# A change to a kernel

A Trainium2 kernel in raw Bass. Each change is traced through the code before it is run; then its result is given, and at the end why.

## The inputs

From the reference program:

~~~python
D_MODEL = 1024
BATCH = 1
SEQ = 512
DEPTH = 2
GRID_W = 64
CTX_LEN = 256
HEAD_DIM = 64
NA_HEADS = 4
NA_WIN_R = 8
NA_WIN_C = 16
ML_HEADS = 4
ML_CONV = 3
ML_CHUNK = 128
MLA_HEADS = 8
MLA_NOPE = 64
MLA_ROPE = 32
MLA_V = 64
Q_LORA = 384
KV_LORA = 256
NA_W = NA_HEADS * HEAD_DIM
ML_W = ML_HEADS * HEAD_DIM
MLA_W = MLA_HEADS * MLA_V
D_MIX = NA_W + ML_W + MLA_W
D_FF = -(-8 * D_MODEL // (3 * 256)) * 256
ROPE_BASE = 10000.0
EPS = 1e-6
Q_BLOCK = 128
NA_SCALE = HEAD_DIM ** -0.5
MLA_SCALE = (MLA_NOPE + MLA_ROPE) ** -0.5
IN_SPLITS = (NA_W, NA_W, NA_W, ML_W, ML_W, ML_W, ML_W, 4 * ML_HEADS, Q_LORA, KV_LORA, MLA_ROPE)
IN_OFFSETS = tuple(sum(IN_SPLITS[:i + 1]) for i in range(len(IN_SPLITS) - 1))
D_IN = sum(IN_SPLITS)
kernel_name = 'hybrid_na_mlstm_mla_dit_block'
_drawn_inputs = setup_inputs
def setup_inputs(seed: int = 0) -> dict:
    key = jax.random.key(seed)
    ks = jax.random.split(key, 24)
    D = D_MODEL
    def nrm(k, shape, s):
        return jax.random.normal(k, shape, jnp.float32) * s
    lin = jnp.linspace(3.0, 6.0, ML_HEADS, dtype=jnp.float32)
    zer = jnp.zeros((ML_HEADS,), jnp.float32)
    gate_base = jnp.concatenate([zer, lin, zer, lin])[None, :]
    return {
        'x': nrm(ks[0], (BATCH, SEQ, D), 1.0),
        'c': nrm(ks[1], (BATCH, D), 1.0),
        'ctx': nrm(ks[2], (BATCH, CTX_LEN, D), 1.0),
        'c_ctx': nrm(ks[3], (D,), 1.0),
        'w_mod': nrm(ks[4], (DEPTH, D, 6 * D), 0.5 * D ** -0.5),
        'b_mod': nrm(ks[5], (DEPTH, 6 * D), 0.02),
        'g_mix': 1.0 + nrm(ks[6], (DEPTH, D), 0.05),
        'g_ffn': 1.0 + nrm(ks[7], (DEPTH, D), 0.05),
        'w_in': nrm(ks[8], (DEPTH, D, D_IN), D ** -0.5),
        'b_gate': gate_base + nrm(ks[9], (DEPTH, 4 * ML_HEADS), 0.1),
        'na_qk_gain': 1.0 + nrm(ks[10], (DEPTH, 2, HEAD_DIM), 0.05),
        'na_rpb': nrm(ks[11], (DEPTH, NA_HEADS, 2 * NA_WIN_R - 1, 2 * NA_WIN_C - 1), 0.2),
        'ml_conv_w': nrm(ks[12], (DEPTH, ML_CONV, 2 * ML_W), ML_CONV ** -0.5),
        'ml_conv_b': nrm(ks[13], (DEPTH, 2 * ML_W), 0.02),
        'ml_head_gain': 1.0 + nrm(ks[14], (DEPTH, ML_HEADS, HEAD_DIM), 0.05),
        'mla_gq': 1.0 + nrm(ks[15], (DEPTH, Q_LORA), 0.05),
        'mla_gkv': 1.0 + nrm(ks[16], (DEPTH, KV_LORA), 0.05),
        'w_uq': nrm(ks[17], (DEPTH, Q_LORA, MLA_HEADS * (MLA_NOPE + MLA_ROPE)), Q_LORA ** -0.5),
        'w_ukv': nrm(ks[18], (DEPTH, KV_LORA, MLA_HEADS * (MLA_NOPE + MLA_V)), KV_LORA ** -0.5),
        'mla_qk_gain': 1.0 + nrm(ks[19], (DEPTH, 2, MLA_NOPE + MLA_ROPE), 0.05),
        'w_out': nrm(ks[20], (DEPTH, D_MIX, D), D_MIX ** -0.5),
        'w_ffn_in': nrm(ks[21], (DEPTH, D, 2 * D_FF), D ** -0.5),
        'w_ffn_out': nrm(ks[22], (DEPTH, D_FF, D), D_FF ** -0.5),
    }
def setup_inputs(seed=0):
    import zlib
    import numpy as np
    out = dict(_drawn_inputs(seed))
    spreads = {}
    factors = {'g_mix': 6.633,
     'na_qk_gain': 8.0,
     'na_rpb': 8.0,
     'ml_conv_b': 36.826,
     'ml_head_gain': 8.0,
     'mla_gq': 8.0,
     'mla_gkv': 8.0,
     'mla_qk_gain': 8.0}
    for name, (base, spread) in spreads.items():
        noise = np.random.default_rng([zlib.crc32(name.encode()), seed]).standard_normal(out[name].shape)
        drawn = base * np.exp(spread * noise) if base else spread * noise
        out[name] = __import__('jax').numpy.asarray(drawn.astype(out[name].dtype))
    for name, factor in factors.items():
        out[name] = (out[name] * factor).astype(out[name].dtype)
    return out
~~~

## The kernel

This version passes the check below. Parts that the changes do not touch are left out, as marked.

~~~python
import concourse.bass as bass
from concourse import mybir
from contextlib import ExitStack
import numpy as np
D_MODEL, SEQ, CTX_LEN, DEPTH = 1024, 512, 256, 2
TOK = CTX_LEN + SEQ
GRID_W, HEAD_DIM = 64, 64
NA_HEADS, NA_WIN_R, NA_WIN_C = 4, 8, 16
ML_HEADS, ML_CHUNK = 4, 128
MLA_HEADS, NOPE, ROPE, V_DIM = 8, 64, 32, 64
QK_DIM = NOPE + ROPE
Q_LORA, KV_LORA = 384, 256
# ... lines 13 to 15 left out
P = 128
KT = D_MODEL // P
TT = TOK // P
CT = CTX_LEN // P
# ... lines 20 to 27 left out
FF0 = 34
# ... lines 29 to 36 left out
UNITS = _u
RAW = 4
MODU = 12
MODC = 2 * MODU
MOD_HEAD = 8
# ... lines 42 to 44 left out
C_GMIX, C_GFFN, C_BMOD = 0, 8, 16
# ... lines 46 to 52 left out
def psum_pair(ps, n):
    return ps[:, 1024 * n + 256:1024 * n + 1024]
def v_banks(ps, b):
    return ps[:, 1024 * b:1024 * b + 1024].rearrange("p (t n) -> p t n", t=2)[:, :, 0:256]
def build(nc, x_t, c_t, w_mod, w_stream, cols, rpb, c_f32, c_rope, c_gate, c_dir, out):
    fp32, fp32r, bf16 = mybir.dt.float32, mybir.dt.float32r, mybir.dt.bfloat16
    ALU, ACT, AX = mybir.AluOpType, mybir.ActivationFunctionType, mybir.AxisListType
    es = ExitStack()
    with es:
        def sb(name, shape, dt=fp32, stack=es):
            return stack.enter_context(nc.sbuf_tensor(name, shape, dt))
        def sem(name):
            return es.enter_context(nc.semaphore(name))
        xres = sb("xres", [P, KT, TOK])
        hhi = sb("hhi", [P, KT, TOK], fp32r)
        hlo = sb("hlo", [P, KT, TOK], fp32r)
        raw = sb("raw", [P, RAW, UW])
        whi = sb("whi", [P, 2, UW], fp32r)
        wlo = sb("wlo", [P, 2, UW], fp32r)
        consts = sb("consts", [P, 3 * P + 256 + 64 + 2])
        ident = consts[:, 0:P]
        ones = consts[:, P:2 * P]
# ... lines 75 to 78 left out
        identb = sb("identb", [P, P], bf16)
        dirmask = sb("dirmask", [P, 2, P], bf16)
        lc = sb("lc", [P, DEPTH, NCOL])
        mods = sb("mods", [P, DEPTH, 48, 2])
        amix = sb("amix", [P, DEPTH, 2, KT, 2])
        cin = sb("cin", [P, KT, 2])
        csil = sb("csil", [P, KT, 32])
        eps = sb("eps", [P, 1])
        stat = sb("stat", [P, 2, 8])
        psum = es.enter_context(nc.psum_tensor("psum", [P, 8 * 512], fp32))
        def bank(n):
            return psum[:, 512 * n:512 * n + 512]
        def scope(fn):
# ... lines 92 to 99 stand in the diff
            return dict(wm=a("wm", [P, RING, 4, 256]), row=a("modrow", [P, 512]))
        def na_scope(a):
            d = dict(qhi=a("naqhi", [P, 2, TOK], fp32r), qlo=a("naqlo", [P, 2, TOK], fp32r),
                     khi=a("nakhi", [P, TOK], fp32r), klo=a("naklo", [P, TOK], fp32r),
                     vhi=a("navhi", [P, TT, 256], fp32r), vlo=a("navlo", [P, TT, 256], fp32r),
                     bias=a("nabias", [P, NA_HEADS, 16, GRID_W]),
                     ohi=a("naohi", [P, 2, TOK], fp32r), olo=a("naolo", [P, 2, TOK], fp32r),
                     rb=a("narpb", [P, 4 * NA_HEADS * NDR]))
            d.update(p=a("nap", [P, 2, TOK]), s2=a("nas2", [P, 2, 512]), dg=a("nadg", [P, 2, P]), of=a("naof", [P, 256]))
            with ExitStack() as s:
                d.update(sq=sb("nasq", [P, TOK], fp32, s), r=sb("nar", [P, TOK], fp32, s), t=sb("nat", [P, TOK], fp32, s))
            d.update(pthi=a("napthi", [P, 2, TT, 256], fp32r), ptlo=a("naptlo", [P, 2, TT, 256], fp32r))
            return d
        def ml_scope(a):
            d = dict(qk1=a("mlqk1", [P, 2, TOK]), osig=a("mlosig", [P, 2, TOK]),
# ... lines 115 to 120 left out
            with ExitStack() as s:
                d["qk0"] = sb("mlqk0", [P, 2, TOK], fp32, s)
            d["o1"] = a("mlo1", [P, 2, TOK], fp32r)
            with ExitStack() as s:
                d["kw"] = sb("mlkw", [P, 2, TT, P], fp32, s)
            d["o0"] = a("mlo0", [P, 2, TOK], fp32r)
            with ExitStack() as s:
                d.update(rows=sb("mlrows", [36, 6, TOK], fp32, s), mask=sb("mlmask", [36, TOK], fp32, s))
            d.update(e=a("mle", [P, 2, 2, 384]), hin=a("mlhin", [P, 2, 2, TT, 65]), hs=a("mlhs", [P, 390]),
                     hsum=a("mlhsum", [P, 2, TT, 64]), sq=a("mlsq", [P, TT, 64]), of=a("mlof", [P, TOK]))
            return d
        def ma_scope(a):
            d = dict(cqhi=a("cqhi", [P, 3, TOK], fp32r), cqlo=a("cqlo", [P, 3, TOK], fp32r),
# ... lines 134 to 139 left out
            with ExitStack() as s:
                d.update(t=sb("mat", [P, TOK], fp32, s))
# ... lines 142 to 144 left out
        def ff_scope(a):
            return dict(uhi=a("uhi", [P, 8, TOK], fp32r), ulo=a("ulo", [P, 8, TOK], fp32r),
                        sa=a("ffsa", [P, 2, TOK]), uf=a("ffuf", [P, 2, TOK]))
        RNG, NRM, NA, ML, MA, FF = (scope(f) for f in (ring_scope, norm_scope, na_scope, ml_scope, ma_scope, ff_scope))
        mrow = RNG["row"]
        dirm = mrow[:, 0:2 * P]
        xin = [sem(f"xin{k}") for k in range(KT)]
        cin_in, const_in, csil_zero = sem("cond_in"), sem("const_in"), sem("csil_zero")
        mod0_in = [sem(f"mod0_in{i}") for i in range(MOD_HEAD // 2)]
        ring_in = [sem(f"ring_in{i}") for i in range(RING)]
        small_in = sem("small_in")
        raw_full = [sem(f"raw_full{i}") for i in range(RAW)]
        hi_done, lo_done = sem("hi_done"), sem("lo_done")
        w_used = sem("w_used")
        pe_phase, act_phase, dve_phase = sem("pe_phase"), sem("act_phase"), sem("dve_phase")
# ... lines 160 to 166 stand in the diff
        x_free = sem("x_free")
        ff_free = sem("ff_free")
        ff_sa, ff_uf, ff_uhi = sem("ff_silu"), sem("ff_prod"), sem("ff_uhi")
        ev_ps, ev_a, ev_d = sem("ev_ps"), sem("ev_a"), sem("ev_d")
        out_done = sem("out_done")
        sq2, rs2 = sem("head_squares"), sem("head_rsqrt")
        bias_ps, bias_ev, o_ps = sem("bias_ps"), sem("bias_ev"), sem("o_ps")
        ml_t, ml_a, ml_d = sem("ml_tensor"), sem("ml_scalar"), sem("ml_vector")
        ma_t, ma_a, ma_d = sem("ma_tensor"), sem("ma_scalar"), sem("ma_vector")
        bank_full = [sem(f"bank_full{i}") for i in range(4)]
        bank_free = [sem(f"bank_free{i}") for i in range(4)]
        k_proj, q_proj, k_sq, q_sq = sem("k_projected"), sem("q_projected"), sem("k_squares"), sem("q_squares")
        k_r, q_r, k_t, q_t = sem("k_rsqrt"), sem("q_rsqrt"), sem("k_scaled"), sem("q_scaled")
        k_hi, q_hi, k_lo, q_lo = sem("k_hi"), sem("q_hi"), sem("k_lo"), sem("q_lo")
        p_lo, av_x, col_max = sem("p_lo"), sem("values_x"), sem("col_max")
        o_rec, o_mul, o_hi, ma_v = sem("o_inverse"), sem("o_scaled"), sem("o_hi"), sem("v_hi")
        HG = D_FF // P
        def FFU(j):
            at = 0
            for g, n in enumerate(FF_GROUPS):
                if j < at + n:
                    return FF_IN[g] - FF0 + 2 * (j - at)
                at += n
            return UNITS - FF0
        def MODN(j):
            return j + (j >= FF_GROUPS[0]) + (j >= FF_GROUPS[0] + FF_GROUPS[1])
        XPL = 8 * (3 + len(FF_GROUPS))
        def u0(l, off):
            return l * UNITS + off
        def ff_psum(par, ab, full):
            if full:
                return psum[:, 1536 * par + TOK * ab:1536 * par + TOK * ab + TOK]
# ... lines 199 to 204 stand in the diff
            return ([0] if l < DEPTH - 1 else []) + [1, 2]
        def att_plan():
            plan, s, b = {}, 0, 0
            for l in range(DEPTH):
                for kind, heads in (("na", NA_HEADS),):
                    for h in range(heads):
                        steps = []
# ... lines 212 to 219 left out
        NAJ = {(l, pr, j): 4 * l + 2 * pr + j for l in range(DEPTH) for pr in range(2) for j in range(2)}
        SMALLS = {(k, l): 16 * (4 * l + n) for l in range(DEPTH) for k, n in (("na", 1), ("ml", 2), ("ma", 4))}
# ... lines 222 to 229 left out
        def ml_unit(l, i):
            g, full = i % 2, l < DEPTH - 1
# ... lines 232 to 238 left out
        A_ = counts(ml_each(["sp", "cq0", "ck0", "o0", "o1", "v0", "v1", "ed", "kt0", "tm", "v2", "dec", "ea0", "eb0"],
                            lambda i: ([f"ea{i + 1}", f"eb{i + 1}"] if i < MLU - 1 else [])
                            + ([f"sq{i // 2 - 1}"] if i in (2, 4, 6) else []) + (["cq1", "ck1"] if i == 2 else [])
# ... lines 242 to 310 left out
        def _(sp):
            sp.dma_start(cin[:, :, :], c_t).then_inc(cin_in, 16)
            for k in range(KT):
                sp.dma_start(xres[:, k, :], x_t[:, k, :]).then_inc(xin[k], 16)
# ... lines 315 to 318 left out
            def load(u):
                if u >= RAW:
                    sp.wait_ge(lo_done, u - RAW + 1)
                sp.dma_start(raw[:, u % RAW, :], w_stream[u]).then_inc(raw_full[u % RAW], 16)
            def load_mod(l, h):
                n = nring[0]
                nring[0] += 1
                if n >= RING:
                    sp.wait_ge(mod_c, 2 * MOD_HEAD + n - RING + 1)
# ... lines 328 to 339 left out
            loads(2, RAW)
            for h in range(2 * MOD_HEAD, 2 * MOD_GATE):
                load_mod(0, h)
            loads(RAW, ML_G + RAW)
            sp.wait_ge(pe_phase, 5)
            for n in range(MOD_GATE, MODC):
                for h in range(2 * n, 2 * n + 2):
                    load_mod(0, h)
                if n < MOD_ML:
                    load(ML_G + RAW + n - MOD_GATE)
            loads(ML_G + RAW + MOD_ML - MOD_GATE, FF0 + 4)
            sp.wait_ge(pe_phase, 9)
            for j in range(HG):
                for h in range(2 * MODN(j), 2 * MODN(j) + 2):
                    load_mod(1, h)
                if j + 1 < HG and MODN(j + 1) > MODN(j) + 1:
                    loads(FF0 + FFU(j) + 4, FF0 + FFU(j) + 6)
                    for h in range(2 * MODN(j) + 2, 2 * MODN(j) + 4):
                        load_mod(1, h)
                    loads(FF0 + FFU(j) + 6, FF0 + FFU(j + 1) + 4)
                else:
                    loads(FF0 + FFU(j) + 4, FF0 + FFU(j + 1) + 4)
            loads(UNITS + 4, DEPTH * UNITS)
            sp.wait_ge(x_free, 2 + DEPTH * XPL)
            for k in range(KT):
                sp.dma_start(out[:, k, :], xres[:, k, CTX_LEN:TOK]).then_inc(out_done, 16)
            sp.wait_ge(out_done, 16 * KT)
        @block.gpsimd
        def _(pool):
            def lo(u, q, first=False):
                pool.wait_ge(hi_done, u + 1)
                if not first:
                    pool.wait_ge(w_used, u - 1)
                for c in range(0, UW, UW // 4):
# ... lines 374 to 384 stand in the diff
            chain, hi_next, nph, smalls = [0], [0], [0], [0]
            def seq(ins):
                chain[0] += 1
                ins.then_inc(act_chain, 1)
                act.wait_ge(act_chain, chain[0])
            def hi(u, q, first=False):
                if isinstance(u, int):
                    act.wait_ge(raw_full[q % RAW], 16 * (u // RAW + 1))
                if not first:
                    act.wait_ge(w_used, u - 1)
                A(whi[:, q % 2, :], raw[:, q % RAW, :], ACT.Copy).then_inc(hi_done, 1)
            def his(upto):
                while hi_next[0] < min(upto, DEPTH * UNITS):
                    hi(hi_next[0], hi_next[0], first=hi_next[0] < 2)
# ... lines 399 to 405 left out
            def rsqrt_of(dst, src, scale):
                n = dst.shape[0]
                seq(A(dst, src, ACT.Ln, bias=eps[0:n, 0:1], scale=scale))
# ... lines 409 to 420 left out
            def norm_phase(l, which, full):
                exp_ln_table()
                n0 = 16 * l + 8 * which
                q0 = 0 if full else CTX_LEN
                for k in range(KT):
                    if l == 0 and which == 0:
                        act.wait_ge(xin[k], 16)
                    if which:
                        his(u0(l, MA_OUT) + k // 2 + 3)
                        act.wait_ge(x_free, 2 + l * XPL + 2 * KT + k + 1)
                    if k >= 2:
                        act.wait_ge(sq_used, n0 + k - 1)
                    A(NRM["sq"][:, k % 2, q0:], xres[:, k, q0:], ACT.Square).then_inc(sq_done, 1)
                act.wait_ge(st_done, 2 * l + which + 1)
                rsqrt_of(NRM["r"][:, q0:], psum_pair(psum, 3)[:, q0:], 1.0 / D_MODEL).then_inc(r_done, 1)
                if l == 0 and which == 0:
                    for n in range(MOD_HEAD):
                        mod_row_of(0, n, bank(n % 4)[:, 0:256])
                        if n == 3:
                            his(2)
# ... lines 441 to 449 stand in the diff
                act.wait_ge(w_used, u0(l, NA_V) + 2)
                for b in range(3):
                    A(NA["vhi"][:, 2 * b:2 * b + 2, :], v_banks(psum, b),
                      ACT.Copy).then_inc(ev_a, 1)
                if l == 0:
                    for n in range(MOD_HEAD, MOD_GATE):
                        mod_row_of(0, n, bank(4)[:, 0:256])
            def na_pair(l, pr, full):
                for j in (0, 1):
# ... lines 459 to 464 left out
                    q0 = 0 if full or j else CTX_LEN
                    A(NA["sq"][:, q0:], psum_pair(psum, 2 + j)[:, q0:], ACT.Square).then_inc(sq2, 1)
# ... lines 467 to 469 left out
                    rsqrt_of(NA["r"][:, q0:], psum_pair(psum, j)[:, q0:], 1.0 / HEAD_DIM).then_inc(rs2, 1)
            def att_act(S, l, kind, heads, scale):
                steps = [st for h in heads for st in PLAN[l, kind, h]]
                def exp_of(s, b, blk, qt, nk):
# ... lines 474 to 477 left out
                    sc = psum_pair(psum, s % 2)
                    st = stat[:, s % 2, :]
                    pb = S["p"][:, s % 2, :]
                    if kind == "na" and blk:
                        A(pb[:, 0:CTX_LEN], sc[:, 0:CTX_LEN], ACT.Exp, bias=st[:, 2:3], accum_out=st[:, 4:5])
                        A(pb[:, CTX_LEN:], S["s2"][:, s % 2, :], ACT.Exp, bias=st[:, 2:3],
                          accum_out=st[:, 5:6]).then_inc(s_exp, 1)
                    else:
                        A(pb[:, 0:nk * P], sc[:, 0:nk * P], ACT.Exp, bias=st[:, 2:3], scale=scale,
# ... lines 487 to 499 left out
            def ml_act(l, full):
                rows, tm, e, va, kt = ML["rows"], ML["tm"], ML["e"], ML["va"], ML["kt"]
                q0 = 0 if full else CTX_LEN
# ... lines 503 to 507 left out
                A(rows[:, 2, :], rows[:, 2, :], ACT.Ln, bias=1.0).then_inc(ml_a, 1)
# ... lines 509 to 523 left out
                for i in range(2):
                    u = u0(l, ML_O) + i
                    act.wait_ge(w_used, u + 1)
                    A(ML["osig"][:, i, q0:], psum_pair(psum, i)[:, q0:], ACT.Sigmoid).then_inc(ml_a, 1)
# ... lines 528 to 557 left out
                def weights(i):
                    h, cs = ml_unit(l, i)
                    for d in range(2):
# ... lines 561 to 563 left out
                        for n, c in enumerate(cs):
                            ins = A(e[:, i % 2, d, P * n:P * n + P], bank(2 + d)[:, P * n:P * n + P], ACT.Exp,
                                    bias=tm[:, c, 0, 32 * d + h:32 * d + h + 1])
                        ins.then_inc(ml_a, 1)
                def square(h):
# ... lines 569 to 572 left out
                    A(ML["sq"][:, c0:, :], ML["hsum"][:, h % 2, c0:, :], ACT.Square).then_inc(ml_a, 1)
# ... lines 574 to 598 left out
            def ma_act(l, full):
                small(MA["tab"][64:96, :], c_rope[64:96, 0:SEQ])
                small(MA["tab"][96:128, :], c_rope[96:128, SEQ:2 * SEQ])
                for n, (off, cnt, div) in enumerate(((MA_CQ, 3, Q_LORA), (MA_CKV, 2, KV_LORA))):
                    q0 = 0 if full or n else CTX_LEN
                    for i in range(cnt):
# ... lines 605 to 609 left out
                        A(MA["sqq"][:, q0:], psum_pair(psum, i)[:, q0:], ACT.Square).then_inc(ma_a, 1)
                    act.wait_ge(ma_t, MT_(l, "c%d" % (3 * n + cnt - 1)))
                    rsqrt_of(MA["r"][:, n, q0:], psum_pair(psum, 3 - n)[:, q0:], 1.0 / div).then_inc(ma_a, 1)
# ... lines 613 to 618 left out
            def latent_act(l, full):
# ... lines 620 to 633 left out
                def v_hi(t):
# ... lines 635 to 637 left out
                    A(v_heads(hhi, t, 1), v[:, :, 1, :], ACT.Copy).then_inc(ma_v, 1)
# ... lines 639 to 644 left out
                def k_rsqrt(h):
                    if G(h):
                        act.wait_ge(k_lo, G(h))
                    for x, (c0, c1) in enumerate(((CTX_LEN, TOK), (0, CTX_LEN))):
                        src, b = filled("sumk", h, x)
                        A(rk[:, c0:c1], src[:, 0:c1 - c0], ACT.Ln, bias=eps[:, 0:1], scale=1.0 / QK_DIM).then_inc(bank_free[b], 1)
# ... lines 651 to 684 left out
                def o_round(h, x):
# ... lines 686 to 688 left out
                    A(hhi[ro, h // 2, ts], MA["of"][ro, cs], ACT.Copy).then_inc(o_hi, 1)
# ... lines 690 to 728 left out
            def ff_act(l, full):
                q0 = 0 if full else CTX_LEN
                j0 = 0
                for g, n in enumerate(FF_GROUPS):
                    b = u0(l, FF_IN[g])
                    his(b + 4)
                    for j in range(j0, j0 + n):
# ... lines 736 to 738 left out
                        A(FF["sa"][:, par, q0:], ff_psum(par, 0, full), ACT.Silu).then_inc(ff_sa, 1)
# ... lines 740 to 750 left out
            for l in range(DEPTH):
# ... lines 752 to 770 left out
                his(u0(l, FF0) + 2)
# ... lines 772 to 774 left out
        def _(pe):
            mm = nc.tensor.matmul
# ... lines 777 to 782 left out
            def mm3(dst, ah, al, bh, bl, first, last):
                mm(dst, ah, bh, start=first, stop=False)
                mm(dst, ah, bl, start=False, stop=False)
                return mm(dst, al, bh, start=False, stop=last)
            def unit(u):
                pe.wait_ge(lo_done, u + 1)
                return whi[:, u % 2, :], wlo[:, u % 2, :]
            def tiles_of(x):
                return lambda k: x[:, k, :]
            def feature_unit(u, pair, rr, srch=None, srcl=None, m=P, nk=KT, at=0, done=True, tiles=None, last=None):
                srch, srcl = (tiles_of(hhi), tiles_of(hlo)) if srch is None else (srch, srcl)
                wh, wl = whi[:, u % 2, :], wlo[:, u % 2, :]
                for r0, r1 in rr:
                    dst = psum_pair(psum, pair)[0:m, r0:r1]
# ... lines 797 to 803 stand in the diff
                                  k == 0, k == nk - 1)
                if done:
                    ins.then_inc(w_used, 1)
                return ins
            def out_units(l, part, ubase, nk, oh, ol, rr):
                per = UW // (nk * P)
                for m in range(KT):
                    u = u0(l, ubase) + m // per
# ... lines 812 to 816 left out
                    ins = feature_unit(u, m % 4, rr, oh, ol, nk=nk, at=(m % per) * nk * P, done=False)
                    ins.then_inc(w_used if m % per == per - 1 else o_ps, 1)
            def mod_chunk(l, n, dst, src):
                for half in range(2):
                    w = src(half)
                    for j in range(4):
                        ins = mm(dst[32 * j:32 * j + 32, 0:256], csil[:, 4 * half + j, :],
                                 w[:, j, :], start=half == 0, stop=half == 1)
                    ins.then_inc(mod_c, 1)
            def mod_turn(l, n, dst):
                e = l * MODC + n
                pe.wait_ge(mod_row, e + 1)
                for u in range(2):
                    c = 256 * (e % 2) + P * u
                    ins = mm(dst[:, 4 * n + 2 * u:4 * n + 2 * u + 2], mrow[:, c:c + P], msel, start=True, stop=True)
                ins.then_inc(mod_tr, 1)
            def ring_chunk(l, n, dst=None):
                e = l * MODC + n
                pe.wait_ge(mod_row, e)
                def src(half):
                    h = 2 * (e - MOD_HEAD) + half
# ... lines 838 to 840 left out
            def mod_head():
                pe.wait_ge(csil_zero, 1)
                pe.wait_ge(act_chain, 1)
                for n in range(MOD_HEAD):
                    pe.wait_ge(mod0_in[n // 2], 32)
                    if n >= 4:
                        pe.wait_ge(mod_row, n - 3)
                    mod_chunk(0, n, bank(n % 4), lambda half: NRM["wm0"][:, n // 2, 4 * half:4 * half + 4, 256 * (n % 2):256 * (n % 2) + 256])
                    if n >= 2:
                        mod_turn(0, n - 2, bank(4))
                mod_turn(0, MOD_HEAD - 2, bank(4))
                mod_turn(0, MOD_HEAD - 1, bank(4))
            def norm_phase(l, which, full):
                if l == 0 and which == 0:
# ... lines 855 to 867 stand in the diff
                        dst = bank(t)[:, 0:256]
                        mm(dst, hhi[:, k, P * t:P * t + P], wh[:, c:c + 256], start=k == 0, stop=False)
                        mm(dst, hlo[:, k, P * t:P * t + P], wh[:, c:c + 256], start=False, stop=False)
                        ins = mm(dst, hhi[:, k, P * t:P * t + P], wl[:, c:c + 256], start=False, stop=k == KT - 1)
                ins.then_inc(w_used, 2)
                pe.wait_ge(small_in, SMALLS["na", l])
                for g in range(16):
                    if g >= 2:
                        pe.wait_ge(bias_ev, 32 * l + 2 * (g - 1))
                    for half in (0, 64):
                        ins = mm(bank(6 + g % 2)[half:half + 64, 0:240], band[:, 60 - 4 * g:60 - 4 * g + 64],
                                 NA["rb"][:, :], start=True, stop=True)
                    ins.then_inc(bias_ps, 1)
                    if l == 0 and g >= 4 and g % 3 == 1:
                        n = MOD_HEAD + g // 3 - 1
                        ring_chunk(0, n, bank(4))
                        if n > MOD_HEAD:
# ... lines 885 to 887 left out
            def na_pair(l, pr, full):
# ... lines 889 to 892 left out
                for j in (0, 1):
                    pe.wait_ge(sq2, NAJ[l, pr, j] + 1)
                    for r0, r1 in ranges(full or j):
                        ins = mm(psum_pair(psum, j)[:, r0:r1], ones2, NA["sq"][:, r0:r1], start=True, stop=True)
                    ins.then_inc(ev_ps, 1)
            def att_pe(S, l, kind, heads, qk_of, vt):
                steps = [(h,) + st for h in heads for st in PLAN[l, kind, h]]
                def scores(h, s, b, blk, qt, nk):
                    if s >= 2:
                        pe.wait_ge(s_exp, s - 1)
                    q0 = blk * 256 + qt * P
# ... lines 904 to 943 left out
            def ml_pe(l, full):
# ... lines 945 to 993 left out
                def products(i):
                    h, cs = ml_unit(l, i)
                    lo, x = 64 * (h % 2), qk[h // 2]
# ... lines 997 to 1011 left out
                def inter(i):
                    h, cs = ml_unit(l, i)
                    lo, pr = 64 * (h % 2), h // 2
# ... lines 1015 to 1115 left out
            def latent_pe(l, full):
# ... lines 1117 to 1196 left out
                def k_sums(h):
                    pe.wait_ge(k_sq, G(h) + 1)
                    for x, (r0, r1) in enumerate(ranges(True)):
                        dst, b = fill("sumk", h, x)
                        mm(dst[:, 0:r1 - r0], ones[0:96, :], MA["sqk"][0:96, r0:r1], start=True, stop=True).then_inc(bank_full[b], 1)
# ... lines 1202 to 1221 left out
                def max_row(h, x):
                    dst, b = fill("row", h, x)
                    pe.wait_ge(col_max, (2 * G(h) if full else MLA_HEADS * (DEPTH - 1) + G(h)) + x + 1)
# ... lines 1225 to 1263 left out
            def ff_in_unit(u, par, ab, full, tiles=None):
                wh, wl = unit(u)
                dst = ff_psum(par, ab, full)
                if full:
                    rr = ((0, 512), (512, TOK)) if ab == 0 else ((0, 256), (256, TOK))
                else:
                    rr = ((CTX_LEN, TOK),)
                q0 = rr[0][0]
# ... lines 1272 to 1278 stand in the diff
                ins.then_inc(w_used, 1)
            def ff_pe(l, full):
                j0 = 0
                for g, n in enumerate(FF_GROUPS):
                    b, bo = u0(l, FF_IN[g]), u0(l, FF_OUT[g])
                    gx = l * XPL + (3 + g) * KT
                    pe.wait_ge(x_free, gx + 2)
                    for j in range(j0, j0 + n):
                        pe.wait_ge(ff_free, l * HG + j + 1)
                        for ab in range(2):
                            ff_in_unit(b + 2 * (j - j0) + ab, j % 2, ab, full,
                                       tiles=16 * l + KT if j == ab == 0 else None)
# ... lines 1291 to 1307 left out
            for l in range(DEPTH):
                full = l < DEPTH - 1
# ... lines 1310 to 1330 left out
                out_units(l, 2, MA_OUT, 4, tiles_of(hhi), tiles_of(hlo), ranges(full))
# ... lines 1332 to 1335 left out
        def _(dve):
# ... lines 1337 to 1347 left out
            def split(hi, lo, src):
                seq(V.tensor_copy(hi, src))
                return V.tensor_tensor(lo, src, hi, ALU.subtract)
            def mod_take(l, n0, n1, src):
                dve.wait_ge(mod_tr, l * MODC + n1)
                m = 2 * (n1 - n0)
                bias = lc[:, l, C_BMOD + 2 * n0:C_BMOD + 2 * n1].unsqueeze(2).broadcast_to([P, m, 2])
                V.tensor_tensor(mods[:, l, 2 * n0:2 * n1, :],
                                src[:, 4 * n0:4 * n1].rearrange("p (m c) -> p m c", c=2), bias, ALU.add)\
                    .then_inc(mod_add, 1)
                taken[0] += 1
                dve.wait_ge(mod_add, taken[0])
            def mod_mix(l, w):
                for c in range(2):
                    ins = V.scalar_tensor_tensor(amix[:, l, w, :, c], mods[:, l, 24 * w + 8:24 * w + 16, c], 1.0,
                                                 lc[:, l, C_GMIX + 8 * w:C_GMIX + 8 * w + 8], ALU.add, ALU.mult)
# ... lines 1364 to 1370 stand in the diff
                    V.tensor_tensor(acc, acc, NRM["sq"][:, k % 2, q0:], ALU.add).then_inc(sq_used, 1)
                else:
                    V.tensor_copy(acc, NRM["sq"][:, 0, q0:]).then_inc(sq_used, 1)
            def norm_phase(l, which, full):
                n0 = 16 * l + 8 * which
                rr = ranges(full)
                if which:
                    add_square(l, which, full, KT - 1)
                else:
                    for k in range(KT):
                        add_square(l, which, full, k)
                if l == 0 and which == 0:
                    mod_take(0, 0, MOD_HEAD, bank(4))
                    mod_mix(0, 0)
                dve.wait_ge(r_done, 2 * l + which + 1)
# ... lines 1386 to 1404 stand in the diff
                per = UW // (nk * P)
                for m in range(KT):
                    if m % per == per - 1:
                        dve.wait_ge(w_used, u0(l, ubase) + m // per + 1)
                    else:
                        dve.wait_ge(o_ps, OPS(l, part) + m - m // per)
                    for r0, r1 in ranges(full):
                        ins = V.scalar_tensor_tensor(xres[:, m, r0:r1], psum_pair(psum, m % 4)[:, r0:r1],
                                                     mods[:, l, 16 + m, cls(r0):cls(r0) + 1],
                                                     xres[:, m, r0:r1], ALU.mult, ALU.add)
# ... lines 1415 to 1417 left out
            def na_inputs(l):
                for b in range(3):
                    dve.wait_ge(ev_a, 3 * l + b + 1)
                    V.tensor_tensor(NA["vlo"][:, 2 * b:2 * b + 2, :], v_banks(psum, b),
                                    NA["vhi"][:, 2 * b:2 * b + 2, :], ALU.subtract)
                for g in range(16):
                    dve.wait_ge(bias_ps, 16 * l + g + 1)
                    for half in range(2):
# ... lines 1426 to 1428 left out
                        ins = V.tensor_tensor(NA["bias"][rs, :, half:half + NDR, 4 * g:4 * g + 4], src, m, ALU.add)
                        ins.then_inc(bias_ev, 1)
                if l == 0:
                    mod_take(0, MOD_HEAD, MOD_GATE, bank(5))
            def na_pair(l, pr, full):
                for j in (0, 1):
                    n = NAJ[l, pr, j]
                    dve.wait_ge(rs2, n + 1)
                    q0 = 0 if full or j else CTX_LEN
                    src = psum_pair(psum, 2 + j)[:, q0:]
                    for a in range(2 if j == 0 else 1):
                        g = C_NAK if j else C_NAQ + a
                        seq(V.scalar_tensor_tensor(NA["t"][:, q0:], src, lc[:, l, g:g + 1], NA["r"][:, q0:], ALU.mult, ALU.mult))
                        hi, lo = (NA["khi"], NA["klo"]) if j else (NA["qhi"][:, a, :], NA["qlo"][:, a, :])
# ... lines 1443 to 1447 left out
            def att_dve(S, l, kind, heads, scale, dst):
# ... lines 1449 to 1474 left out
                def lo_of(h, s, b, blk, qt, nk):
                    dve.wait_ge(pt_hi, s + 1)
                    V.tensor_tensor(S["ptlo"][:, b % 2, 0:nk, P * qt:P * qt + P],
                                    psum_pair(psum, 2)[:, 0:nk * P].rearrange("p (k q) -> p k q", q=P),
                                    S["pthi"][:, b % 2, 0:nk, P * qt:P * qt + P], ALU.subtract).then_inc(pt_lo, 1)
# ... lines 1480 to 1497 left out
            def ml_dve(l, full):
                rows, tm, e, va, qk, hin = ML["rows"], ML["tm"], ML["e"], ML["va"], (ML["qk0"], ML["qk1"]), ML["hin"]
                small, st, kt, den = ML["small"], ML["st"], ML["kt"], ML["den"]
                c0, q0 = (0, 0) if full else (CT, CTX_LEN)
# ... lines 1502 to 1613 left out
                def squares(h):
                    dve.wait_ge(ml_a, A_(l, f"sq{h}"))
                    if h:
                        dve.wait_ge(ml_d, D_(l, f"hn{h - 1}"))
                    V.tensor_reduce(ML["ssq"][:, c0:], ML["sq"][:, c0:, :], AX.X, ALU.add).then_inc(ml_d, 1)
# ... lines 1619 to 1622 left out
                def gate(pr):
# ... lines 1624 to 1628 left out
                    split(o[:, 0, q0:], o[:, 1, q0:], of).then_inc(ml_d, 1)
# ... lines 1630 to 1657 left out
            def ma_dve(l, full):
                for n, (cnt, col, hi, lo) in enumerate(((3, C_CQ, MA["cqhi"], MA["cqlo"]), (2, C_CKV, MA["ckhi"], MA["cklo"]))):
                    dve.wait_ge(ma_a, MA_A(l, f"r{n}"))
                    q0 = 0 if full or n else CTX_LEN
# ... lines 1662 to 1685 left out
            def latent_dve(l, full):
# ... lines 1687 to 1694 left out
                def probs_lo(h, i):
# ... lines 1696 to 1706 left out
                    V.tensor_tensor(MA["plo"][:, s % 3, :], MA["p"][:, s % 2, :], MA["phi"][:, s % 3, :],
                                    ALU.subtract).then_inc(p_lo, 1)
                def v_lo(t):
# ... lines 1710 to 1713 left out
                    V.tensor_tensor(v_heads(hlo, t, 1), v[:, :, 1, :], v_heads(hhi, t, 1), ALU.subtract).then_inc(bank_free[at % 4], 1)
# ... lines 1715 to 1722 left out
                def k_rest(h):
                    dve.wait_ge(k_hi, G(h) + 1)
                    V.tensor_tensor(MA["klo"][0:96, h % 2, :], rk[0:96, :], MA["khi"][0:96, h % 2, :], ALU.subtract).then_inc(k_lo, 1)
                def q_rest(h):
                    dve.wait_ge(q_hi, G(h) + 1)
                    V.tensor_tensor(MA["qlo"][0:96, h % 2, 0:qw], rq[0:96, 0:qw], MA["qhi"][0:96, h % 2, 0:qw],
                                    ALU.subtract).then_inc(q_lo, 1)
# ... lines 1730 to 1749 left out
                        V.tensor_tensor(MA["of"][ro, cs], bank(AV_BANK)[ro, :], MA["rec"][ro, cs], ALU.mult).then_inc(o_mul, 1)
                    else:
                        at = RINGS[l, "avc", h]
                        seq(V.tensor_tensor(MA["of"][ro, cs], bank(RING_BANKS[at % 4])[ro, 0:CTX_LEN], MA["rec"][ro, cs], ALU.mult))
# ... lines 1754 to 1759 left out
                    V.tensor_tensor(hlo[ro, h // 2, ts], MA["of"][ro, cs], hhi[ro, h // 2, ts], ALU.subtract)
# ... lines 1761 to 1802 left out
            def ff_dve(l, full):
                q0 = 0 if full else CTX_LEN
                j0 = 0
                for g, n in enumerate(FF_GROUPS):
                    b, bo = u0(l, FF_IN[g]), u0(l, FF_OUT[g])
                    gj, gx = l * HG + j0, l * XPL + (3 + g) * KT
                    for j in range(j0, j0 + n):
                        uf, hi_, lo_ = FF["uf"][:, j % 2, q0:], FF["uhi"][:, j - j0, q0:], FF["ulo"][:, j - j0, q0:]
                        dve.wait_ge(ff_sa, l * HG + j + 1)
                        V.tensor_tensor(uf, FF["sa"][:, j % 2, q0:], ff_psum(j % 2, 1, full), ALU.mult).then_inc(ff_uf, 1)
# ... lines 1813 to 1815 left out
                        V.tensor_tensor(lo_, uf, hi_, ALU.subtract).then_inc(ff_free, 1)
# ... lines 1817 to 1886 left out
        for at, n in ((0, 0), (64, 1), (32, 2), (96, 3)):
# ... lines 1888 to 1921 left out
def columns(g_mix, g_ffn, b_mod, na_qk_gain, b_gate, ml_conv_w, ml_conv_b, ml_head_gain, mla_gq, mla_gkv, mla_qk_gain):
    c = np.zeros((P, DEPTH, NCOL), np.float32)
    tiles = lambda v: v.reshape(-1, P).T
# ... lines 1925 to 2011 left out
~~~

## The check

Each version is built for the chip and then run in the instruction-level simulator with its race detector on. The run must end, and the outputs must be finite and agree with the reference within bounds. A version can fail by a data race, a semaphore race, a deadlock, NaN or inf, wrong values, a read of memory that it has not written, or a refusal by the build. The simulator fills memory that was never written with NaN and refuses most reads of bytes that still belong to an earlier tile. The race detector takes semaphore waits and drains, with what follows from them, as order. Queue order serves between TensorE's matmuls and transposes, except in the row-tile case below; on another engine it does not order a compute instruction's write after an earlier compute instruction's read, whatever the distance. It also counts as data races, when nothing orders them, two engines on one PSUM bank and 32-partition quadrant, reads included; two matmuls from different row tiles of one tiling mode into one bank and quadrant; and two Pool instructions in which different Q7 cores both read or both write the same 16 partitions, the cores being counted from each operand's start partition. A wait on an engine's compute instruction covers its earlier compute instructions. Most reads of SBUF or PSUM bytes last written under another tensor's name are refused, padding included.

## Change 1, to the kernel above

~~~diff
--- before.py
+++ after.py
@@ -92,8 +92,10 @@
             with ExitStack() as s:
                 return fn(lambda name, shape, dt=fp32: sb(name, shape, dt, s))
         def norm_scope(a):
-            d = dict(sq=a("n_sq", [P, 2, TOK]), r=a("n_r", [P, TOK]), t=a("n_t", [P, 2, TOK]))
-            d["wm0"] = a("wm0", [P, MOD_HEAD // 2, KT, 512])
+            d = dict(sq=a("n_sq", [P, 2, TOK]), r=a("n_r", [P, TOK]), acc=a("n_acc", [P, TOK]))
+            with ExitStack() as s:
+                d["wm0"] = sb("wm0", [P, MOD_HEAD // 2, KT, 512], fp32, s)
+            d["t"] = a("n_t", [P, 4, TOK])
             return d
         def ring_scope(a):
             a("below_ring", [P, RING_AT])
@@ -160,7 +162,7 @@
         act_chain, dve_chain = sem("act_chain"), sem("dve_chain")
         mod_c, mod_row, mod_tr, mod_add = (sem(x) for x in ("mod_halves", "mod_rows", "mod_turned", "mod_added"))
         sq_done, sq_used, st_done = sem("sq_done"), sem("sq_used"), sem("st_done")
-        r_done, t_done, h_hi, h_lo = sem("r_done"), sem("t_done"), sem("h_hi"), sem("h_lo")
+        r_done, t_done, h_hi, h_lo, h_lo_p = (sem(x) for x in ("r_done", "t_done", "h_hi", "h_lo", "h_lo_pool"))
         s_ps, s_nmx, s_exp, s_rs = (sem(x) for x in ("scores", "negmax", "exps", "inv_rowsum"))
         t_ps, pt_hi, pt_lo = sem("probsT"), sem("probsT_hi"), sem("probsT_lo")
         inv_ps, pv_ps, o_lo = sem("inv_rows"), sem("pv"), sem("o_lo")
@@ -199,6 +201,12 @@
             return psum[:, 1536 * par + SEQ * ab:1536 * par + SEQ * ab + SEQ]
         def ranges(full):
             return [(CTX_LEN, TOK), (0, CTX_LEN)] if full else [(CTX_LEN, TOK)]
+        ON_POOL = (1, 3, 5)
+        def h_ready(n0, k):
+            if k in ON_POOL:
+                return h_lo_p, len(ON_POOL) * (n0 // KT) + ON_POOL.index(k) + 1
+            rest = [x for x in range(KT) if x not in ON_POOL]
+            return h_lo, len(rest) * (n0 // KT) + rest.index(k) + 1
         def cls(r0):
             return 1 if r0 == 0 else 0
         def att_blocks(l):
@@ -374,11 +382,31 @@
                     ins = nc.gpsimd.tensor_tensor(wlo[:, q % 2, c:c + UW // 4], raw[:, q % RAW, c:c + UW // 4],
                                                   whi[:, q % 2, c:c + UW // 4], ALU.subtract)
                 ins.then_inc(lo_done, 1)
-            for q in range(RAW):
-                lo(q, q, first=q < 2)
-            with pool.Fori(1, DEPTH * UNITS // RAW) as i:
-                for q in range(RAW):
-                    lo(i * RAW + q, q)
+            def units(u, upto):
+                n = (upto - u) // RAW
+                if n:
+                    with pool.Fori(0, n) as i:
+                        for q in range(RAW):
+                            lo(i * RAW + (u + q), (u + q) % RAW)
+                for q in range(u + n * RAW, upto):
+                    lo(q, q)
+            def norm_part(l, which, full):
+                n0, q0 = 16 * l + 8 * which, 0 if full else CTX_LEN
+                for k in ON_POOL:
+                    pool.wait_ge(h_hi, n0 + k + 1)
+                    nc.gpsimd.tensor_tensor(hlo[:, k, q0:], NRM["t"][:, k % 4, q0:], hhi[:, k, q0:], ALU.subtract).then_inc(h_lo_p, 1)
+            for q in range(2):
+                lo(q, q, first=True)
+            at = 2
+            for l in range(DEPTH):
+                full = l < DEPTH - 1
+                if l:
+                    units(at, u0(l, 2))
+                norm_part(l, 0, True)
+                units(u0(l, 2), u0(l, FF0 + 2))
+                at = u0(l, FF0 + 2)
+                norm_part(l, 1, full)
+            units(at, u0(DEPTH, 0))
         @block.scalar
         def _(act):
             A = nc.scalar.activation
@@ -441,9 +469,14 @@
                 for k in range(KT):
                     act.wait_ge(t_done, n0 + k + 1)
                     rr = ranges(full)
+                    t = NRM["t"][:, k % 4, :]
                     for r0, r1 in rr:
-                        ins = A(hhi[:, k, r0:r1], NRM["t"][:, k % 2, r0:r1], ACT.Identity,
+                        ins = A(hhi[:, k, r0:r1], t[:, r0:r1], ACT.Identity,
                                 bias=mods[:, l, 24 * which + k, cls(r0):cls(r0) + 1])
+                    if k in ON_POOL:
+                        for r0, r1 in rr:
+                            ins = A(t[:, r0:r1], t[:, r0:r1], ACT.Identity,
+                                    bias=mods[:, l, 24 * which + k, cls(r0):cls(r0) + 1])
                     ins.then_inc(h_hi, 1)
             def na_inputs(l):
                 small(NA["rb"][:, :], rpb[l])
@@ -797,7 +830,7 @@
                     for k in range(nk):
                         c = at + k * m
                         if tiles is not None and r0 == rr[0][0]:
-                            pe.wait_ge(h_lo, tiles + k + 1)
+                            pe.wait_ge(*h_ready(tiles, k))
                         if last is not None and r0 == rr[0][0] and k == nk - 1:
                             pe.wait_ge(ff_free, last)
                         ins = mm3(dst, wh[:, c:c + m], wl[:, c:c + m], srch(k)[:, r0:r1], srcl(k)[:, r0:r1],
@@ -855,13 +888,13 @@
                     pe.wait_ge(const_in, 48)
                 pe.wait_ge(sq_used, 8 * (2 * l + which) + KT)
                 for r0, r1 in ranges(full):
-                    ins = mm(psum_pair(psum, 3)[:, r0:r1], ones, NRM["t"][:, 0, r0:r1], start=True, stop=True)
+                    ins = mm(psum_pair(psum, 3)[:, r0:r1], ones, NRM["acc"][:, r0:r1], start=True, stop=True)
                 ins.then_inc(st_done, 1)
             def na_inputs(l):
                 ua, ub = u0(l, NA_V), u0(l, NA_V) + 1
                 (ah, al), (bh, bl) = unit(ua), unit(ub)
                 for k in range(KT):
-                    pe.wait_ge(h_lo, 16 * l + k + 1)
+                    pe.wait_ge(*h_ready(16 * l, k))
                     wh, wl = (ah, al) if k < 4 else (bh, bl)
                     c = 256 * (k % 4)
                     for t in range(TT):
@@ -1272,7 +1305,7 @@
                 for i, (r0, r1) in enumerate(rr):
                     for k in range(KT):
                         if tiles is not None and i == 0:
-                            pe.wait_ge(h_lo, tiles + k + 1)
+                            pe.wait_ge(*h_ready(tiles, k))
                         c = P * k
                         ins = mm3(dst[:, r0 - q0:r1 - q0], wh[:, c:c + P], wl[:, c:c + P],
                                   hhi[:, k, r0:r1], hlo[:, k, r0:r1], k == 0, k == KT - 1)
@@ -1364,7 +1397,7 @@
                 seq(ins)
             def add_square(l, which, full, k):
                 n0, q0 = 16 * l + 8 * which, 0 if full else CTX_LEN
-                acc = NRM["t"][:, 0, q0:]
+                acc = NRM["acc"][:, q0:]
                 dve.wait_ge(sq_done, n0 + k + 1)
                 if k:
                     dve.wait_ge(sq_used, n0 + k)
@@ -1386,19 +1419,19 @@
                 def lower(k):
                     dve.wait_ge(h_hi, n0 + k + 1)
                     for r0, r1 in rr:
-                        ins = V.scalar_tensor_tensor(hlo[:, k, r0:r1], NRM["t"][:, k % 2, r0:r1],
+                        ins = V.scalar_tensor_tensor(hlo[:, k, r0:r1], NRM["t"][:, k % 4, r0:r1],
                                                      mods[:, l, 24 * which + k, cls(r0):cls(r0) + 1],
                                                      hhi[:, k, r0:r1], ALU.add, ALU.subtract)
                     ins.then_inc(h_lo, 1)
                 for k in range(KT):
-                    if k >= 2:
-                        dve.wait_ge(h_lo, n0 + k - 1)
+                    if k >= 4:
+                        dve.wait_ge(*h_ready(n0, k - 4))
                     for r0, r1 in rr:
-                        ins = V.scalar_tensor_tensor(NRM["t"][:, k % 2, r0:r1], xres[:, k, r0:r1],
+                        ins = V.scalar_tensor_tensor(NRM["t"][:, k % 4, r0:r1], xres[:, k, r0:r1],
                                                      amix[:, l, which, k, cls(r0):cls(r0) + 1],
                                                      NRM["r"][:, r0:r1], ALU.mult, ALU.mult)
                     ins.then_inc(t_done, 1)
-                    if k:
+                    if k and k - 1 not in ON_POOL:
                         lower(k - 1)
                 lower(KT - 1)
             def out_add(l, part, ubase, nk, full):
~~~

### Trace

1. The diff, hunk by hunk.
 - norm_scope: `sq`, `r`, new `acc` `[P, TOK]`. `wm0` goes on a nested stack that closes, then `t` `[P, 4, TOK]` is allocated over `wm0`'s start.
 - Semaphores: adds `h_lo_p`.
 - `ON_POOL = (1, 3, 5)` and `h_ready(n0, k)`, which picks the semaphore and count.
 - Pool: the fixed loop becomes `units`, plus `norm_part`, which writes `hlo` for k = 1, 3, 5.
 - ACT norm: `t` slot k % 4; for Pool tiles an in-place `t = t + bias`.
 - PE: three waits use `h_ready`; the statistics matmul reads `acc`.
 - DVE: `add_square` uses `acc`; `lower` and the t writes use k % 4, with reuse distance 4 and `lower` skipped for Pool tiles.

2. Addresses. Relative to the scope base, `sq` takes 0..6144 bytes, `r` 6144..9216 and `acc` 9216..12288. The old `t[:, 0]` was also at 9216..12288, so the accumulator that runs during the output projection touches the same bytes as before. `wm0` is 4·8·512·4 = 65536 bytes at 12288..77824; it ended at 80896 before. `t` is 12288 bytes at 12288..24576. The scope therefore shrinks, and a ring that cleared the old end clears the new one.

3. Can `t` overwrite `wm0` while TensorE still reads it? In layer 0, `mod_take(0, 0, MOD_HEAD, bank(4))` waits `mod_tr` for 8. The last `mod_turn` follows every `mod_chunk` in the TensorE queue, and the PSUM page states that matmuls complete in program order. The t writes come after that and after `r_done`. They also cover every byte later read under the name `t`: 0..TOK when full, q0.. otherwise. This aliasing holds.

4. Can a later scope write 15360..24576 while `t` is still in use? In NA, `qhi` and `qlo` fill 0..12288, `khi` 12288..15360, `klo` 15360..18432 and `vhi` 18432..24576. `vhi` is written after `act.wait_ge(w_used, u0(l, NA_V) + 2)`, and that TensorE work waited on `h_ready` for all eight k. Pool, DVE and ACT readers are thereby finished. In FF, `uhi` occupies 0..24576, and its first write depends on the unit with `j == ab == 0`, which also waits on all eight tiles.

5. Entry to a norm phase. For which = 1 the DVE's output adds wait `w_used` of the output units, so TensorE's reads of the earlier scope are over; the `sq_used`, `st_done`, `r_done` chain covers ACT's and DVE's own earlier reads before a t write. The wider `t` finds no unordered old reader in the printed lines.

6. `h_ready` counts. The rest list is 0, 2, 4, 6, 7. For n0 = 0: k = 0 gives h_lo 1, k = 2 gives 2, k = 7 gives 5; k = 1 gives h_lo_p 1, k = 5 gives 3. For l = 1, which = 1, n0 = 24 and n0 // KT = 3: k = 7 gives 20 and k = 5 gives 12. The DVE increments h_lo five times per phase: `lower(k - 1)` runs for k - 1 = 0, 2, 4, 6, then `lower(KT - 1)`. Pool adds three. The counts match, and each semaphore has one incrementing engine.

7. DVE reuse of `t`. At k = 4 it waits for tile 0 (h_lo 1); at k = 5 for tile 1 (h_lo_p 1); at k = 7 for tile 3 (h_lo_p 2). Pool waited `h_hi`, which covers ACT's reads and writes of that tile. A DVE reader gets its wait as well. So between-engine reuse is ordered.

8. Pool operands. `tensor_tensor` takes `hlo`, `t` and `hhi`, all in SBUF, all starting at partition 0, so each core keeps to its own 16 partitions. No PSUM operand appears. Arithmetic: hi is the rounding of t·+bias, and Pool subtracts it from the fp32 `t` that ACT rewrote with the same bias, so the remainder is right.

9. Pool order against ACT. In layer 0, `lo` of 0 and 1 precedes norm_part, and ACT does `his(2)` during the head rows. For which = 1, Pool needs units up to FF0 + 2 = 36 first. ACT's `his(u0(l, MA_OUT) + k // 2 + 3)` reaches MA_OUT + 6 at k = 7, before any `h_hi`; the value of MA_OUT is in a left-out line. For l = 1, which = 0, Pool needs `hi` up to UNITS + 2 before its norm part. Whether ACT issues that before its norm is left out, so a deadlock there is neither shown nor excluded.

10. `units`. The loop passes `i * RAW + (u + q)` with slot `(u + q) % RAW`; RAW is 4, so q % 2 parity also stays constant over trips. The remainder loop uses `lo(q, q)`. From 2 to 36: 34 units, 8 trips and remainder 34, 35. Every unit is visited once.

11. ACT's in-place update. For k = 1 in a full phase, rr = [(256, 768), (0, 256)], and the queue holds four activations:
 - A1 reads t[256:768], writes hhi;
 - A2 reads t[0:256], writes hhi;
 - A3 reads and writes t[256:768];
 - A4 reads and writes t[0:256].
 Is A3's write ordered after A1's read? The only wait is `act.wait_ge(t_done, n0 + k + 1)`, ahead of A1. A1 and A2 carry no increment; only A4 gets `then_inc(h_hi, 1)`. Neither `seq` nor a drain stands between them.

12. Does queue order close it? The Trainium skill's PSUM page calls the ScalarE queue strict FIFO, but the ScalarE page adds that back-to-back ACTIVATEs overlap by about 93 ns, so FIFO issue alone is not completion. The check says that on an engine other than TensorE queue order does not order a write after an earlier read, whatever the distance. A1 to A3 is exactly that, and A2 to A4 likewise. The DVE code respects the rule: before rewriting a `t` slot that its own `lower` read, it waits on its own h_lo. In the last phase, l = 1 and which = 1, rr has one range and A1 and A3 are adjacent.

13. Ranking. The unordered write after read on `t[:, 1, :]` occurs on every schedule, in the very first norm phase of layer 0 at k = 1, before any layer-1 ordering doubt of step 9. The values would likely be right in effect, but the race detector reports unordered accesses. The forecast is a data race on ScalarE's in-place add of `t`.

Verdict before the run: it fails with a data race (chance of passing: 8 in 100).

### Result

The version passed the check. It also gave the right result on a Trainium2 chip.

## Why change 1 passed

A near version failed with a data race:

~~~text
RaceCondition: Single-core race (core 0)
WRITE(wm) without proper synchronization with prior op WRITE(wm0) that updates mod0_in3 to 32, but this WRITE only waited on mod0_in3 >= 0. Both are SDMA packets (numbered per (queue, engine) ring, over the whole run, in the order their producers registered them): prior is packets on HWDGE queue of SP (qSPDynamicHW) engines 0,1,2,3,4,5,6,7,8,9,10,11,12,13,14,15 (#21 on engine 0); current is packets on HWDGE queue of SP (qSPDynamicHW) engines 0,1,2,3,4,5,6,7,8,9,10,11,12,13,14,15 (#24 on engine 0): same ring (engine 0), but no packet from #21 up to (not including) #24 carries DMB or WB, and a b [cut]
[cut]
~~~

From that version to this one:

~~~diff
--- before.py
+++ after.py
@@ -93,6 +93,8 @@
                 return fn(lambda name, shape, dt=fp32: sb(name, shape, dt, s))
         def norm_scope(a):
-            d = dict(sq=a("n_sq", [P, 2, TOK]), r=a("n_r", [P, TOK]), t=a("n_t", [P, 4, TOK]))
-            d["wm0"] = a("wm0", [P, MOD_HEAD // 2, KT, 512])
+            d = dict(sq=a("n_sq", [P, 2, TOK]), r=a("n_r", [P, TOK]), acc=a("n_acc", [P, TOK]))
+            with ExitStack() as s:
+                d["wm0"] = sb("wm0", [P, MOD_HEAD // 2, KT, 512], fp32, s)
+            d["t"] = a("n_t", [P, 4, TOK])
             return d
         def ring_scope(a):
@@ -887,5 +889,5 @@
                 pe.wait_ge(sq_used, 8 * (2 * l + which) + KT)
                 for r0, r1 in ranges(full):
-                    ins = mm(psum_pair(psum, 3)[:, r0:r1], ones, NRM["t"][:, 0, r0:r1], start=True, stop=True)
+                    ins = mm(psum_pair(psum, 3)[:, r0:r1], ones, NRM["acc"][:, r0:r1], start=True, stop=True)
                 ins.then_inc(st_done, 1)
             def na_inputs(l):
@@ -1396,5 +1398,5 @@
             def add_square(l, which, full, k):
                 n0, q0 = 16 * l + 8 * which, 0 if full else CTX_LEN
-                acc = NRM["t"][:, 0, q0:]
+                acc = NRM["acc"][:, q0:]
                 dve.wait_ge(sq_done, n0 + k + 1)
                 if k:
~~~

The easiest place to break was `wm0`'s upper end. The SP queue writes `wm` early: `load_mod` waits on `mod_c` only `if n >= RING`, so the first ring loads do not wait for `wm0`'s loads or readers.

In the near version `t` had four slots below `wm0`. `sq`, `r` and `t` took 6144 + 3072 + 12288 bytes, so `wm0` lay at 21504..87040, 6144 above its earlier end of 80896. The message names a write of `wm` unordered after the `wm0` write that brings `mod0_in3` to 32, which likely lies in the last quarter, 70656..87040. `RING_AT` is not printed, but the message shows the overlap.

Here the nested stack puts `wm0` at 12288..77824, below the earlier end, and `d["t"] = a("n_t", [P, 4, TOK])` reuses its first 12288 bytes.

That overlay needs the separate `acc`: squares are summed while `wm0` is still live, so a sum left in `t[:, 0]` would land in it. `acc` keeps 9216..12288. The first `t` write follows `mod_take(0, 0, MOD_HEAD, bank(4))`, whose `mod_tr` wait covers every TensorE read of `wm0`; the PSUM page states that matmuls complete in program order.

The trace in hindsight. Step 11's list of operands and waits is true. Step 12 went wrong, and step 13 called its race certain on every schedule. Step 12 took `A(t[:, r0:r1], t[:, r0:r1], ACT.Identity,` as a bare write after the earlier read by the `hhi` activation, and applied the check's sentence on writes after reads without asking whether an in-place instruction falls under it.

The printed operands show the difference. The later activation reads the same range of `t` that it writes. Its write of an element follows its own read of it, and on the strict FIFO queue that the PSUM page gives ScalarE, that read likely follows the earlier one. The 93 ns overlap cited in step 12 does not contradict this.

The simulator reported no race, so the check's wording and the run differ if the sentence is read to cover this pair; why the detector accepts it is not shown. The correct chip result comes from a separate run.

Step 9 left layer 1's Pool order open; no deadlock occurred. The sums of steps 2, 4, 6 and 7 recount correctly, and step 2 closed the near version's danger.

To carry over. When a buffer grows in a scope shared with an early DMA ring, add up the end of every tensor below the ring, and check that whatever is overlaid is first written after the last reader. Treat an in-place update of exactly the range that an earlier instruction on the same engine's queue only read as a different case from a write that does not read its target, and do not call it a certain race.
